# A change to a kernel

A Trainium2 kernel in Tile for eight cores. Each change is traced through the code before it is run; then its result is given, and at the end why.

## The inputs

From the reference program:

~~~python
D_MODEL = 2048
BATCH = 1
SEQ = 256
DEPTH = 2
N_MIXERS = 2
N_CONF = (DEPTH + 1) // 2
N_MAMBA = DEPTH // 2
CONF_KERNEL = 31
D_FF = 4 * D_MODEL
MB_EXPAND = 2
D_INNER = MB_EXPAND * D_MODEL
MB_HEADDIM = 64
MB_HEADS = D_INNER // MB_HEADDIM
MB_GROUPS = 8
MB_HPG = MB_HEADS // MB_GROUPS
MB_STATE = 128
MB_CONV = 4
MB_CHUNK = 128
MB_CONV_CH = D_INNER + 2 * MB_GROUPS * MB_STATE
MB_IN_COLS = 2 * D_INNER + 2 * MB_GROUPS * MB_STATE + MB_HEADS
EPS = 1e-6
kernel_name = "hybrid_conformer_conv_mamba2_ssd_adaln"
_drawn_inputs = setup_float32
def setup_float32(seed: int = 0) -> dict:
    key = jax.random.key(0)
    ks = jax.random.split(key, 32)
    f32 = jnp.float32
    def nrm(k, shape, scale):
        return jax.random.normal(k, shape, f32) * scale
    dt0 = jnp.exp(jax.random.uniform(ks[20], (N_MAMBA, MB_HEADS), f32, np.log(1e-3), np.log(1e-1)))
    dt_bias = dt0 + jnp.log(-jnp.expm1(-dt0))
    a_log = jnp.log(jax.random.uniform(ks[21], (N_MAMBA, MB_HEADS), f32, 1.0, 16.0))
    return {
        "x": nrm(ks[0], (BATCH, SEQ, D_MODEL), 1.0),
        "c": nrm(ks[1], (BATCH, D_MODEL), 1.0),
        "w_mod": nrm(ks[2], (DEPTH, D_MODEL, 6 * D_MODEL), 0.5 * D_MODEL ** -0.5),
        "b_mod": nrm(ks[3], (DEPTH, 6 * D_MODEL), 0.02),
        "norm_mix_g": 1.0 + nrm(ks[4], (DEPTH, D_MODEL), 0.02),
        "norm_mlp_g": 1.0 + nrm(ks[5], (DEPTH, D_MODEL), 0.02),
        "final_norm_g": 1.0 + nrm(ks[6], (D_MODEL,), 0.02),
        "cf_w_pw1": nrm(ks[7], (N_CONF, D_MODEL, 2 * D_MODEL), D_MODEL ** -0.5),
        "cf_b_pw1": nrm(ks[8], (N_CONF, 2 * D_MODEL), 0.02),
        "cf_w_dw": nrm(ks[9], (N_CONF, CONF_KERNEL, D_MODEL), CONF_KERNEL ** -0.5),
        "cf_b_dw": nrm(ks[10], (N_CONF, D_MODEL), 0.02),
        "cf_ln_g": 1.0 + nrm(ks[11], (N_CONF, D_MODEL), 0.02),
        "cf_ln_b": nrm(ks[12], (N_CONF, D_MODEL), 0.02),
        "cf_w_pw2": nrm(ks[13], (N_CONF, D_MODEL, D_MODEL), D_MODEL ** -0.5),
        "cf_b_pw2": nrm(ks[14], (N_CONF, D_MODEL), 0.02),
        "mb_w_in": nrm(ks[15], (N_MAMBA, D_MODEL, MB_IN_COLS), D_MODEL ** -0.5),
        "mb_conv_w": nrm(ks[16], (N_MAMBA, MB_CONV, MB_CONV_CH), MB_CONV ** -0.5),
        "mb_conv_b": nrm(ks[17], (N_MAMBA, MB_CONV_CH), 0.02),
        "mb_dt_bias": dt_bias,
        "mb_a_log": a_log,
        "mb_d": 1.0 + nrm(ks[18], (N_MAMBA, MB_HEADS), 0.02),
        "mb_norm_g": 1.0 + nrm(ks[19], (N_MAMBA, D_INNER), 0.02),
        "mb_w_out": nrm(ks[22], (N_MAMBA, D_INNER, D_MODEL), D_INNER ** -0.5),
        "mlp_w1": nrm(ks[23], (DEPTH, D_MODEL, D_FF), D_MODEL ** -0.5),
        "mlp_w2": nrm(ks[24], (DEPTH, D_FF, D_MODEL), D_FF ** -0.5),
    }
def setup_float32(seed=0):
    import zlib
    import numpy as np
    out = dict(_drawn_inputs(seed))
    spreads = {}
    factors = {'norm_mix_g': 6.126,
     'norm_mlp_g': 4.384,
     'final_norm_g': 7.93,
     'cf_b_pw1': 8.0,
     'cf_b_dw': 6.936,
     'cf_ln_g': 8.0,
     'cf_ln_b': 8.0,
     'cf_b_pw2': 8.0,
     'mb_conv_b': 54.687,
     'mb_d': 64.0,
     'mb_norm_g': 64.0}
    for name, (base, spread) in spreads.items():
        noise = np.random.default_rng([zlib.crc32(name.encode()), seed]).standard_normal(out[name].shape)
        drawn = base * np.exp(spread * noise) if base else spread * noise
        out[name] = __import__('jax').numpy.asarray(drawn.astype(out[name].dtype))
    for name, factor in factors.items():
        out[name] = (out[name] * factor).astype(out[name].dtype)
    return out
def setup_inputs():
    return {k: jnp.asarray(v).astype(jnp.bfloat16) for k, v in setup_float32(0).items()}
~~~

## The kernel

This version passes the check below. Parts that the changes do not touch are left out, as marked.

~~~python
from concourse import mybir
import concourse.bass as bass
G8 = [list(range(8))]
AX = ("core_a", "core_b", "hbm")
BF = mybir.dt.bfloat16
F32 = mybir.dt.float32
I32 = mybir.dt.int32
ET = mybir.EngineType
ACT = mybir.ActivationFunctionType
ALU = mybir.AluOpType
EPS = 1e-6
NRING = 12
# ... lines 13 to 32 left out
def kernel(tc, ins, outs):
# ... lines 34 to 45 left out
    ):
        nc.allow_non_contiguous_dma(reason="small vectors").__enter__()
        def mmps(shape, dt=F32):
            return psA.tile(shape, dt, name="mm", tag="mm")
        def smps(shape, dt=F32):
            return psB.tile(shape, dt, name="sm", tag="sm")
# ... lines 52 to 61 left out
        def col_chunk(src, c0, nm):
            w = ring.tile([128, 16, 256], BF, name="w", tag="w")
            v = src.rearrange("(k p) c -> p k c", p=128)
            for q in range(4):
                wdma(w[:, 4 * q:4 * q + 4, :], v[:, 4 * q:4 * q + 4, c0])
            return w
        def row_chunk(src, kt, c0, n, nm):
            w = ring.tile([128, kt, n], BF, name="w", tag="w")
            v = src.rearrange("(k p) c -> p k c", p=128)
            step = kt // 4
            for q in range(4):
                wdma(w[:, q * step:(q + 1) * step, :], v[:, q * step:(q + 1) * step, c0:c0 + n])
            return w
        identb = cp.tile([128, 128], BF, name="identb")
        identf = cp.tile([128, 128], F32, name="identf")
        triu = cp.tile([128, 128], F32, name="triu")
        trilb = cp.tile([128, 128], BF, name="trilb")
        triub = cp.tile([128, 128], BF, name="triub")
        onesf = cp.tile([128, 128], F32, name="onesf")
# ... lines 81 to 87 left out
        VC = cp.tile([6, 768], BF, name="VC")
# ... lines 89 to 116 left out
        trilf = t1p.tile([128, 128], F32, name="trilf")
# ... lines 118 to 130 left out
        def mod_chunk(i, s):
            return col_chunk(wm[i], bass.ds(pid * 256 + s * 2048, 256), f"m{i}{s}")
# ... lines 133 to 145 left out
        w1 = [col_chunk(ins["mlp_w1"][0], slice(256 * q, 256 * q + 256), "w1") for q in range(4)]
        csg = cp.tile([16, 128], F32, name="csg")
        chl = cp.tile([16, 2, 128], BF, name="chl")
        scT = cp.tile([128, 16, 2], BF, name="scT")
# ... lines 150 to 153 left out
        pt = smps([128, 2, 16], BF)
        for j in range(2):
            nc.tensor.transpose(pt[:, j, :], chl[:, j, :], identb[0:16, 0:16])
        nc.vector.tensor_copy(scT[:], pt[:].rearrange("p j k -> p k j"))
        def columns(V, rows, n, name):
            pt_ = smps([128, n, rows + rows % 2], BF)
            for j in range(n):
                nc.tensor.transpose(pt_[:, j, 0:rows], V[:, 128 * j:128 * j + 128], identb[0:rows, 0:rows])
            cl = cp.tile([128, n, rows], F32, name=name)
# ... lines 163 to 165 left out
        diag = wp.tile([128, 62, 128], BF, name="diag", tag="diag")
        dq = [[], []]
        for a in range(2):
            for j in range(31):
                dq[j % 5 == 4].append(2 * j + a)
        def diags(n, eng):
            for _ in range(min(n, len(dq[eng]))):
                j = dq[eng].pop(0)
                sc_ = dwc[:, j % 2, j // 2:j // 2 + 1]
                if eng:
                    nc.scalar.activation(diag[:, j, :], identb[:], ACT.Copy, scale=sc_)
                else:
                    nc.vector.tensor_scalar(diag[:, j, :], identb[:], sc_, None, ALU.mult)
        mod = [cp.tile([128, 6, 2], F32, name=f"mod{i}") for i in range(2)]
        Gs = cp.tile([128, 4, 2], F32, name="Gs")
        def mod_mm(i, s, w, split=False):
            if split:
                pss = [smps([128, 2]) for _ in range(2)]
                for k in range(16):
                    for a in range(2):
                        nc.tensor.matmul(pss[a][:], lhsT=w[:, k, a * 128:a * 128 + 128], rhs=scT[:, k, :],
                                         start=(k == 0), stop=(k == 15))
                pss = [p_[:] for p_ in pss]
            else:
                ps = smps([128, 2, 2])
                for a in range(2):
                    for k in range(16):
                        nc.tensor.matmul(ps[:, a, :], lhsT=w[:, k, a * 128:a * 128 + 128], rhs=scT[:, k, :],
                                         start=(k == 0), stop=(k == 15))
                pss = [ps[:, a, :] for a in range(2)]
            for a in range(2):
                nc.vector.tensor_scalar(mod[i][:, s, a:a + 1], pss[a][:, 0:1], colsA[:, a, 6 * i + s:6 * i + s + 1], pss[a][:, 1:2],
                                        ALU.add, ALU.add)
            if s in (1, 4):
                g = colsA[:, :, 12 + i] if s == 1 else colsB[:, :, i]
                nc.vector.scalar_tensor_tensor(out=Gs[:, 2 * i + (s == 4), :], in0=mod[i][:, s, :], scalar=1.0, in1=g,
                                               op0=ALU.add, op1=ALU.mult)
        mpay = wp.tile([128, 4], F32, name="mpay")
        mall = wp.tile([128, 8, 4], F32, name="mall")
        sall = [wp.tile([128, 8, 2], F32, name=f"sall{t}") for t in range(2)]
# ... lines 206 to 209 left out
        sq_junk = wp.tile([128, 2048], BF, name="sqj", tag="la0")
        u0 = wp.tile([128, 16, 2, 128], BF, name="u0", tag="u0")
        def x_sq(t):
            ss = tp.tile([128, 2], F32, name="ss")
            for q in range(2):
                nc.scalar.activation(sq_junk[:, 0:1024], xt[:, t, 1024 * q:1024 * q + 1024], ACT.Square, accum_out=ss[:, q:q + 1])
            return ss
        def x_rs(ss):
            rs = tp.tile([128, 1], F32, name="rs")
            nc.vector.tensor_add(rs[:], ss[:, 0:1], ss[:, 1:2])
            nc.vector.tensor_scalar(rs[:], rs[:], 1.0 / 2048, EPS, ALU.mult, ALU.add)
            nc.gpsimd.tensor_tensor(rs[:], rs[:], mhalf[:], ALU.pow)
            return rs
        def x_xn(t, rs):
            xn = wp.tile([128, 2048], BF, name=f"xn{t}", tag=f"xn{t}")
            nc.vector.tensor_scalar(xn[:], xt[:, t, :], rs[:], None, ALU.mult)
            return xn
        def x_tr(t, xn):
            for q in range(2):
                px = mmps([128, 8, 128], BF)
                for j in range(8):
                    nc.tensor.transpose(px[:, j, :], xn[:, (8 * q + j) * 128:(8 * q + j + 1) * 128], identb[:])
                if q == 0:
                    nc.vector.tensor_copy(u0[:, 8 * q:8 * q + 8, t, :], px[:])
                else:
                    nc.scalar.copy(u0[:, 8 * q:8 * q + 8, t, :], px[:])
# ... lines 236 to 240 left out
        mod_mm(0, 1, w_sc, True)
# ... lines 242 to 245 left out
        mod_mm(0, 0, w_sh, True)
# ... lines 247 to 251 left out
        def u0_apply(t, lo, hi):
            for kt in range(lo, hi):
                R, a = kt // 2, kt % 2
                if kt % 3 == 2:
                    nc.scalar.activation(u0[:, kt, t], u0[:, kt, t], ACT.Identity, scale=mall[:, R, a:a + 1], bias=mall[:, R, 2 + a:3 + a])
                else:
                    nc.vector.tensor_scalar(u0[:, kt, t], u0[:, kt, t], mall[:, R, a:a + 1], mall[:, R, 2 + a:3 + a], ALU.mult, ALU.add)
# ... lines 259 to 263 left out
        la = [wp.tile([128, 8, 2, 128], BF, name=f"la{t}", tag=f"la{t}") for t in range(2)]
        c_la = [opn(f"l{t}", [la[t][:]]) for t in range(2)]
        gt_ = wp.tile([128, 2, 8, 2, 132], BF, name="gath", tag="xt")
# ... lines 267 to 269 left out
        for t in range(2):
            rt_ = wp.tile([128, 2, 8, 128], BF, name=f"recv{t}", tag=f"xn{t}")
            recvs.append([rt_[:, a] for a in range(2)])
        c_x = [opn("x0", recvs[0], 2), None]
        dtb = cp.tile([128, 8], BF, name="dtb")
        alog = cp.tile([128, 8], BF, name="alog")
        dsk = cp.tile([128, 4], BF, name="dsk")
        fg = cp.tile([128, 256], BF, name="fg")
        nc.gpsimd.memset(VC[:], 0.0)
        nc.gpsimd.dma_start(out=dtb[:], in_=ins["mb_dt_bias"][:, :].to_broadcast([128, 8]))
        nc.gpsimd.dma_start(out=alog[:], in_=ins["mb_a_log"][:, :].to_broadcast([128, 8]))
        dv = ins["mb_d"][:, :].rearrange("o (a s) -> o s a", s=2)
        for s in range(2):
            nc.gpsimd.dma_start(out=dsk[64 * s:64 * s + 64, :], in_=dv[:, s, :].to_broadcast([64, 4]))
        nc.gpsimd.dma_start(out=fg[:], in_=ins["final_norm_g"][:].unsqueeze(0).to_broadcast([128, 256]))
        cw, cb = ins["mb_conv_w"][0], ins["mb_conv_b"]
        nc.gpsimd.dma_start(out=VC[0:4, 0:512], in_=cw[:, bass.ds(pid * 512, 512)])
        nc.gpsimd.dma_start(out=VC[4:5, 0:512], in_=cb[:, bass.ds(pid * 512, 512)])
        nc.gpsimd.dma_start(out=VC[5:6, 0:512], in_=ins["mb_norm_g"][:, :])
        for j in range(2):
            nc.gpsimd.dma_start(out=VC[0:4, 512 + 128 * j:640 + 128 * j], in_=cw[:, bass.ds(pid * 128 + 4096 + 1024 * j, 128)])
# ... lines 291 to 296 stand in the diff
            w = wg if half else wa
            pvs[t][half] = mmps([128, 2, 128])
            for m in range(2):
                for k in range(16):
                    nc.tensor.matmul(pvs[t][half][:, m, :], lhsT=w[:, k, m * 128:m * 128 + 128], rhs=u0[:, k, t, :],
                                     start=(k == 0), stop=(k == 15))
                if hook and m == 0:
                    hook()
            if half == 1:
                for m in range(2):
                    sg = tp.tile([128, 128], F32, name="sg")
                    nc.scalar.activation(sg[:], pvs[t][1][:, m, :], ACT.Sigmoid, bias=colsA[:, m, 15:16])
                    nc.vector.scalar_tensor_tensor(out=vb[m][:, 30 + 128 * t:158 + 128 * t], in0=pvs[t][0][:, m, :],
                                                   scalar=colsA[:, m, 14:15], in1=sg[:], op0=ALU.add, op1=ALU.mult)
        def x_res(t):
            ph = smps([128, 2, 128], BF)
            for a in range(2):
                nc.tensor.transpose(ph[:, a, :], xl[:, t, a * 128:(a + 1) * 128], identb[:])
            nc.scalar.copy(hT[t][0][:], ph[:])
        def rowdiag(cols_, n, scale):
            dg = tp.tile([128, n, 128], F32, name=f"dg{n}")
            for j in range(n):
                nc.vector.tensor_scalar(dg[:, j, :], identf[:], cols_[:, j:j + 1], scale, ALU.mult, ALU.mult)
            return dg
        def rowmm(dg, n):
            pb = smps([128, n, 128])
            nc.tensor.matmul(pb[:], lhsT=onesf[:], rhs=dg[:], start=True, stop=True)
            return pb
        def rowbc(cols_, n, tag, scale=1.0, pool=None):
            pb = rowmm(rowdiag(cols_, n, scale), n)
            rb = (pool or tp).tile([128, n, 128], F32, name=f"rb{n}{tag}")
            nc.vector.tensor_copy(rb[:], pb[:])
            return rb
        spay = [wp.tile([128, 2], F32, name=f"spay{t}") for t in range(2)]
        lpay = [wp.tile([128, 2, 128], BF, name=f"lpay{t}") for t in range(2)]
        ys, ybs = [], []
        for t in range(2):
            ys.append(wp.tile([128, 2, 128], F32, name=f"y{t}", tag=f"y{t}"))
            ybs.append(wp.tile([128, 2, 2, 128], BF, name=f"yb{t}", tag=f"yb{t}"))
        def dwconv_mm(t, a):
            pc = mmps([128, 128])
# ... lines 338 to 341 left out
        def dwconv_post(t, a, pc):
            nc.vector.tensor_scalar(ys[t][:, a, :], pc[:], colsB[:, a, 2:3], None, ALU.add)
            nc.scalar.activation(ybs[t][:, 1, a], pc[:], ACT.Square, bias=colsB[:, a, 2:3])
# ... lines 345 to 347 left out
        def ln_stats(t):
            pst = smps([128, 2])
# ... lines 350 to 352 left out
            nc.vector.tensor_scalar(spay[t][:], pst[:], 1.0 / 2048, None, ALU.mult)
            inc = c_st[t].remote_dma_broadcast_einops(sall[t][:], spay[t][:], remote_sem=c_st[t].sems[0], repeat="R p f -> S p R f")
            c_st[t].wait_inc(c_st[t].sems[0], inc, acquire=[sall[t][:]])
        def ln_p1(t, hook=None):
            st = tp.tile([128, 2], F32, name="st")
            nc.vector.tensor_reduce(st[:], sall[t][:].rearrange("p r f -> p f r"), mybir.AxisListType.X, ALU.add)
            va = tp.tile([128, 1], F32, name="va")
            nc.vector.tensor_scalar(va[:], st[:, 0:1], st[:, 0:1], st[:, 1:2], ALU.mult, ALU.subtract)
            nc.vector.tensor_scalar(va[:], va[:], -1.0, EPS, ALU.mult, ALU.add)
            rr = tp.tile([128, 2], F32, name="rr")
# ... lines 363 to 365 left out
        def ln_p2(t, c, dg):
            rb = rowmm(dg, 2)
            yn = t1p.tile([128, 2, 128], F32, name="yn")
            nc.vector.tensor_mul(yn[:], ys[t][:], rb[:, 0:1, :].broadcast_to([128, 2, 128]))
            nc.vector.tensor_sub(yn[:], yn[:], rb[:, 1:2, :].broadcast_to([128, 2, 128]))
            for a in range(2):
                nc.scalar.activation(lpay[t][:, a, :], yn[:, a, :], ACT.Silu, scale=colsB[:, a, 3:4], bias=colsB[:, a, 4:5])
            inc = c.remote_dma_broadcast_einops(la[t][:], lpay[t][:], remote_sem=c.sems[0], repeat="R p a f -> S p R a f")
            c.wait_inc(c.sems[0], inc, acquire=[la[t][:]])
        def send_a(t, h, i, which, a):
            if a == 0:
                nc.vector.tensor_copy(pays[t][:, :, 128:129], mod[i][:, 0 if which == 0 else 3, :].unsqueeze(2))
            nc.vector.tensor_scalar(pays[t][:, a, 0:128], h[:, a, :], Gs[:, 2 * i + which, a:a + 1], None, ALU.mult)
            nc.scalar.activation(hs[t][:, a, :], h[:, a, :], ACT.Square)
        def send_b(t, c):
            pay = pays[t]
            pst = smps([128, 1])
# ... lines 383 to 388 left out
        hs = [wp.tile([128, 2, 128], BF, name=f"hs{t}") for t in range(2)]
# ... lines 390 to 393 left out
        def norm_r1(t, nm):
            st = tp.tile([128, 1], F32, name="st1")
            nc.vector.tensor_reduce(st[:], gath[t][:, :, 0, 130:132], mybir.AxisListType.XY, ALU.add)
            ms = tp.tile([128, 1], F32, name="ms")
            nc.vector.tensor_scalar(ms[:], st[:], 1.0 / 2048, EPS, ALU.mult, ALU.add)
            rc = wp.tile([128, 1], F32, name=f"rc{t}_{nm}")
            rsqrt(rc[:], ms[:])
            return rc, rowdiag(rc, 1, 1.0 / 16)
        def norm_r2(t, dg):
            pb = rowmm(dg, 1)
            rb = wp.tile([128, 1, 128], F32, name=f"rb1h{t}")
            nc.vector.tensor_copy(rb[:], pb[:])
            return rb
        pb2 = cp.tile([128, 2], F32, name="pb2")
        hb = [wp.tile([128, 2, 128], F32, name=f"hb{t}") for t in range(2)]
        def pw2(t):
            pm = [mmps([128, 128]) for m in range(2)]
            for m in range(2):
# ... lines 412 to 414 left out
                nc.vector.scalar_tensor_tensor(out=hT[t][1][:, m, :], in0=pm[m][:], scalar=mod[0][:, 2, m:m + 1], in1=hb[t][:, m, :],
                                               op0=ALU.mult, op1=ALU.add)
# ... lines 417 to 433 left out
        warm = cp.tile([1, 8], F32, name="warm")
        dgA = ln_p1(0, lambda: dwconv_post(1, 1, pcB))
        nc.scalar.activation(warm[:], onesf[0:1, 0:8], ACT.Silu)
        ln_stats(1)
        ln_p2(0, c_la[0], dgA)
        mod_mm(0, 2, w_g1)
        nc.vector.tensor_mul(pb2[:], colsB[:, :, 5], mod[0][:, 2, :])
        for t in range(2):
            for a in range(2):
                nc.vector.tensor_scalar(hb[t][:, a, :], hT[t][0][:, a, :], pb2[:, a:a + 1], None, ALU.add)
        mod_mm(0, 4, w_m4)
        dgB = ln_p1(1)
        mod_mm(0, 3, w_m3)
# ... lines 447 to 449 left out
        c_x[1] = opn("x1", recvs[1], 2)
        parts = [None, None]
        def mk_parts(t):
            pt_ = wp.tile([128, 2, 8, 128], BF, name=f"part{t}", tag=f"la{t}")
            parts[t] = [pt_[:, a] for a in range(2)]
        def evac_norm(t, ps, n, rb):
            tm = tp.tile([128, 2, 128], F32, name="tm")
            sc = tp.tile([128, 2], F32, name="shc")
            nc.vector.tensor_copy(sc[:, 0:n], ps[:, 0:n, 128])
            nc.vector.tensor_mul(tm[:, 0:n, :], ps[:, 0:n, 0:128], rb[:].broadcast_to([128, n, 128]))
# ... lines 460 to 464 left out
        hid = [wp.tile([128, 8, 128], BF, name=f"hid{t}") for t in range(2)]
        def mlp1(t, w1, nm, ev=None):
            def evac(q):
                tm, sc = evac_norm(t, pss[q], 2, rb)
                r_ = tp.tile([128, 2, 128], F32, name="rl")
                for j in range(2):
                    nc.scalar.activation(r_[:, j, :], tm[:, j, :], ACT.Relu, bias=sc[:, j:j + 1])
                nc.scalar.activation(hid[t][:, 2 * q:2 * q + 2, :], r_[:], ACT.Square)
            pss = []
            for q in range(4):
                ps = mmps([128, 2, 129])
                for j in range(2):
                    mm_k16(ps[:, j, :], w1[q], j, gath[t])
                pss.append(ps)
                if q == 0:
                    _, dg = norm_r1(t, nm)
                if q == 1:
                    rb = norm_r2(t, dg)
                    evac(0)
                if q:
                    evac(q)
                for f in (ev or {}).get(q, ()):
                    f()
        def a2a(t, a, c):
            inc = c.remote_dma_broadcast_einops(recvs[t][a], parts[t][a], remote_sem=c.sems[a], rearrange="R p S f -> S p R f")
            c.wait_inc(c.sems[a], inc, acquire=[recvs[t][a]])
        def evac_part(t, a, q, ps):
            if q == 0:
                nc.vector.tensor_copy(parts[t][a][:, 4 * q:4 * q + 4, :], ps[:])
            else:
                nc.scalar.copy(parts[t][a][:, 4 * q:4 * q + 4, :], ps[:])
        def mlp2(t, a, w2, c, hook=None):
            for q in range(2):
                ps = mmps([128, 4, 128])
                for j in range(4):
                    S = 4 * q + j
                    for k in range(8):
                        c0 = (S % 2) * 256 + a * 128
                        nc.tensor.matmul(ps[:, j, :], lhsT=w2[S // 2][:, k, c0:c0 + 128], rhs=hid[t][:, k, :],
                                         start=(k == 0), stop=(k == 7))
                evac_part(t, a, q, ps)
                if hook:
                    hook()
            a2a(t, a, c)
        def reduce_(t, a):
            rd = tp.tile([128, 128], F32, name=f"rd{a}")
            nc.vector.tensor_reduce(rd[:], recvs[t][a].rearrange("p r f -> p f r"), mybir.AxisListType.X, ALU.add)
            return rd
        def residual(t, a, hin, hout, g):
            rd = reduce_(t, a)
            nc.vector.scalar_tensor_tensor(out=hout[:, a, :], in0=rd[:], scalar=g[:, a:a + 1], in1=hin[:, a, :],
                                           op0=ALU.mult, op1=ALU.add)
        w_05 = mod_chunk(0, 5)
        w2 = [row_chunk(ins["mlp_w2"][0], 8, 512 * q, 512, "w2") for q in range(4)]
        w_11 = mod_chunk(1, 1)
        w_10 = mod_chunk(1, 0)
        w_12 = mod_chunk(1, 2)
        mk_parts(0)
        mk_parts(1)
        mlp1(0, w1, "0")
        c_g[0] = opn("g0", [gath[0]])
        colsC = columns(VC, 6, 6, "colsC")
        diagm = wp.tile([128, 24, 128], BF, name="diagm", tag="u0")
        dmq = list(range(24))
        def mk_diagm():
            for j in range(6):
                k = dmq.pop(0)
                if j % 2:
                    nc.scalar.activation(diagm[:, k, :], identb[:], ACT.Copy, scale=colsC[:, k // 4, k % 4:k % 4 + 1])
                else:
                    nc.vector.tensor_scalar(diagm[:, k, :], identb[:], colsC[:, k // 4, k % 4:k % 4 + 1], None, ALU.mult)
        mod_mm(0, 5, w_05)
        mlp2(0, 0, w2, c_x[0], mk_diagm)
        mlp2(0, 1, w2, c_x[0], mk_diagm)
        mod_mm(1, 1, w_11)
        g20, g11 = mod[0][:, 5, :], mod[1][:, 2, :]
        def resid(t, a, v, g, i, which):
            def f():
                residual(t, a, hT[t][v], hT[t][v + 1], g)
                send_a(t, hT[t][v + 1], i, which, a)
            return f
        def send(t, x=True):
            def f():
                send_b(t, c_g[t])
# ... lines 549 to 559 stand in the diff
        wBC = ring.tile([128, 16, 256], BF, name="w", tag="w")
        wiv = wi.rearrange("(k p) c -> p k c", p=128)
        for b in range(2):
            for q in range(2):
                wdma(wBC[:, 8 * q:8 * q + 8, 128 * b:128 * b + 128], wiv[:, 8 * q:8 * q + 8, bass.ds(pid * 128 + 8192 + 1024 * b, 128)])
        wX = [col_chunk(wi, bass.ds(pid * 512 + 4096 + 256 * q, 256), "wx") for q in range(2)]
        wZ = [col_chunk(wi, bass.ds(pid * 512 + 256 * q, 256), "wz") for q in range(2)]
        MB = wp.tile([128, 62, 128], BF, name="MB", tag="diag")
        mbf = MB[:].rearrange("p a b -> p (a b)")
        mo = 0
        def carve(*shape):
            nonlocal mo
            n = 1
            for d in shape:
                n *= d
            v = mbf[:, mo:mo + n]
            mo += n
            if len(shape) == 2:
                return v.rearrange("p (a b) -> p a b", a=shape[0])
            return v
        xbc = carve(6, 259)
        mo += 2
        nc.vector.memset(xbc[:, :, 0:3], 0.0)
        Abc = cp.tile([128, 8], F32, name="Abc")
        nc.scalar.activation(Abc[:], alog[:], ACT.Exp)
        nc.vector.tensor_scalar(Abc[:], Abc[:], -1.0, None, ALU.mult)
        dskf = cp.tile([128, 4], F32, name="dskf")
        nc.vector.tensor_copy(dskf[:], dsk[:])
        xc = [carve(6, 128) for t in range(2)]
# ... lines 589 to 602 stand in the diff
            for k in range(16):
                nc.tensor.matmul(pd[:, 0, :], lhsT=g[:, k // 2, k % 2, 0:128], rhs=wdt[:, k, :], start=(k == 0), stop=(k == 15))
            for k in range(16):
                nc.tensor.matmul(pd[:, 1, :], lhsT=g[:, k // 2, k % 2, 128:129].broadcast_to([128, 128]), rhs=wdt[:, k, :],
                                 start=(k == 0), stop=(k == 15))
            return pd
        rbs = [None, None]
        def dt_post(t, pd, rc):
            db = tp.tile([128, 8], F32, name="db")
            nc.vector.tensor_add(db[:], pd[:, 1, :], dtb[:])
            dr = tp.tile([128, 8], F32, name="dr")
            nc.vector.tensor_scalar(dr[:], pd[:, 0, :], rc[:], 1.0 / 16, ALU.mult, ALU.mult)
            nc.vector.tensor_add(dr[:], dr[:], db[:])
            na = tp.tile([128, 8], F32, name="na")
            nc.vector.tensor_scalar(na[:], dr[:], -1.0, None, ALU.mult)
            nc.vector.tensor_tensor(na[:], na[:], dr[:], ALU.min)
            nc.scalar.activation(na[:], na[:], ACT.Exp)
            nc.scalar.activation(na[:], na[:], ACT.Ln, bias=1.0)
            nc.vector.scalar_tensor_tensor(out=dts[t][:], in0=dr[:], scalar=0.0, in1=na[:], op0=ALU.max, op1=ALU.add)
            da = tp.tile([128, 8], F32, name="da")
# ... lines 623 to 628 stand in the diff
                mm_k16(ps[:, j, :], w, j, gath[t])
            return ps
        def xbc_post(t, m0, ps):
            tm, sc = evac_norm(t, ps, 2, rbs[t])
            for j in range(2):
                nc.scalar.activation(xbc[:, m0 + j, 3 + 128 * t:131 + 128 * t], tm[:, j, :], ACT.Identity, bias=sc[:, j:j + 1])
        def w_conv(t, m0):
            pc = mmps([128, 2, 128])
            for j in range(2):
                for tap in range(4):
                    nc.tensor.matmul(pc[:, j, :], lhsT=diagm[:, 4 * (m0 + j) + tap, :],
                                     rhs=xbc[:, m0 + j, 128 * t + tap:128 * t + tap + 128], start=(tap == 0), stop=(tap == 3))
            for j in range(2):
                nc.scalar.activation(xc[t][:, m0 + j, :], pc[:, j, :], ACT.Silu, bias=colsC[:, m0 + j, 4:5])
        def z_post(t, q, ps):
# ... lines 644 to 714 stand in the diff
                nc.tensor.matmul(pst[:], lhsT=ysqs[t][:, a, :], rhs=onesb[:], start=(a == 0), stop=(a == 3))
            ms = tp.tile([128, 1], F32, name="msm")
            nc.vector.tensor_scalar(ms[:], pst[:], 1.0 / 512, EPS, ALU.mult, ALU.add)
            rc = tp.tile([128, 1], F32, name="rcm")
            rsqrt(rc[:], ms[:])
            return rowdiag(rc, 1, 1.0 / 16)
        def ssd_rb(dg):
            pb = rowmm(dg, 1)
# ... lines 723 to 729 stand in the diff
                    S = 4 * q + j
                    for k in range(4):
# ... lines 732 to 750 stand in the diff
        resid(1, 1, 1, g20, 1, 0)()
        pZ0 = w_main(0, wZ[0])
# ... lines 753 to 801 stand in the diff
        def mk_g2b():
            mod_mm(1, 5, w_15)
            g2d = t1p.tile([128, 2, 128], F32, name="dg2")
            for a in range(2):
                nc.vector.tensor_scalar(g2d[:, a, :], identf[:], mod[1][:, 5, a:a + 1], None, ALU.mult)
            pg2 = smps([128, 2, 128])
            nc.tensor.matmul(pg2[:], lhsT=onesf[:], rhs=g2d[:], start=True, stop=True)
            nc.scalar.copy(g2b[:], pg2[:])
        def mk_htok(t):
            ph = smps([128, 2, 128])
            for a in range(2):
                nc.tensor.transpose(ph[:, a, :], hT[t][3][:, a, :], identf[:])
            nc.scalar.copy(htok[t][:], ph[:])
        ov = out[0].rearrange("(t p) d -> t p d", p=128)
        fpay = [wp.tile([128, 260], BF, name=f"fpay{t}") for t in range(2)]
        fa_ = wp.tile([128, 2, 8, 260], BF, name="fall", tag="u0")
        fall = [fa_[:, t] for t in range(2)]
        for t in range(2):
            nc.vector.memset(fpay[t][:, 256:260], 0.0)
        def mlp2f(t, a, c):
            for q in range(2):
                ps = mmps([128, 4, 128])
                for cc_ in range(2):
                    for k in range(8):
                        nc.tensor.matmul(ps[:, 2 * cc_:2 * cc_ + 2, :], lhsT=hid[t][:, k, :],
                                         rhs=w2b[2 * q + cc_][:, k, :].rearrange("p (s f) -> p s f", s=2)[:, :, a * 128:a * 128 + 128],
                                         start=(k == 0), stop=(k == 7))
                evac_part(t, a, q, ps)
            a2a(t, a, c)
        hfs = [wp.tile([128, 2, 128], F32, name=f"hf{t}", tag=f"y{t}") for t in range(2)]
        sqs = [wp.tile([128, 2], F32, name=f"sqf{t}") for t in range(2)]
        def fin_a(t, a):
# ... lines 834 to 837 left out
            jk = tp.tile([128, 128], BF, name="jk")
            nc.scalar.activation(jk[:], hf[:, a, :], ACT.Square, accum_out=sqs[t][:, a:a + 1])
            nc.vector.tensor_mul(fpay[t][:, a * 128:a * 128 + 128], hf[:, a, :], fg[:, a * 128:a * 128 + 128])
        def fin_send(t, c):
            sq1 = tp.tile([128, 1], F32, name="sqs")
# ... lines 843 to 847 left out
        def fin_out(t):
            st = tp.tile([128, 1], F32, name="stf")
            nc.vector.tensor_reduce(st[:], fall[t][:, :, 256:258], mybir.AxisListType.XY, ALU.add)
            rc = tp.tile([128, 1], F32, name="rcf")
            nc.vector.tensor_scalar(rc[:], st[:], 1.0 / 2048, EPS, ALU.mult, ALU.add)
            nc.gpsimd.tensor_tensor(rc[:], rc[:], mhalf[:], ALU.pow)
            ot = ring.tile([128, 8, 256], BF, name=f"ot{t}", tag="w")
            nc.vector.tensor_scalar(ot[:], fall[t][:, :, 0:256], rc[:], None, ALU.mult)
# ... lines 856 to 859 left out
        mlp1(0, w1b, "1", {2: [resid(1, 0, 2, g11, 1, 1)], 3: [resid(1, 1, 2, g11, 1, 1)]})
        send(1)()
        mk_cf()
        mk_g2b()
        mlp2f(0, 0, c_x[0])
        mk_htok(0)
        mlp2f(0, 1, c_x[0])
        mk_htok(1)
        mlp1(1, w1b, "1", {1: [lambda: fin_a(0, 0)], 2: [lambda: fin_a(0, 1), lambda: fin_send(0, c_f[0])]})
        c_f[1] = opn("g1", [fall[1]])
        mlp2f(1, 0, c_x[1])
        fin_out(0)
        mlp2f(1, 1, c_x[1])
# ... lines 873 to 876 left out
~~~

## The check

Each version is built for the chip and then run in the instruction-level simulator with its race detector on. The run must end, and the outputs must be finite and agree with the reference within bounds. A version can fail by a data race, a semaphore race, a deadlock, NaN or inf, wrong values, a read of memory that it has not written, or a refusal by the build. The simulator fills memory that was never written with NaN and refuses most reads of bytes that still belong to an earlier tile. Tile gives a tile its slot at its first write; tiles of one tag take their slots in the order in which the code first writes them, while other ready work may be reordered; a deadlock over slots is found when the kernel is built.

## Change 1, to the kernel above

~~~diff
--- before.py
+++ after.py
@@ -291,6 +291,8 @@
             nc.gpsimd.dma_start(out=VC[4:5, 512 + 128 * j:640 + 128 * j], in_=cb[:, bass.ds(pid * 128 + 4096 + 1024 * j, 128)])
         nc.gpsimd.tensor_copy(triub[:], triu[:])
         nc.gpsimd.tensor_copy(trilb[:], trilf[:])
+        maskneg = cp.tile([128, 128], BF, name="maskneg")
+        nc.gpsimd.tensor_scalar(maskneg[:], trilf[:], -1e30, None, ALU.mult)
         hT = [[wp.tile([128, 2, 128], F32, name=f"hT{t}_{v}", tag=f"hT{t}_{v % 2}") for v in range(4)] for t in range(2)]
         pvs = [[None, None], [None, None]]
         def pw1(t, half, hook=None):
@@ -549,11 +551,10 @@
                 c_x[t] = opn(f"x{t}", recvs[t], 2)
             return f
         mod_mm(1, 0, w_10)
-        mlp1(1, w1, "0", {1: [resid(0, 0, 1, g20, 1, 0)], 2: [resid(0, 1, 1, g20, 1, 0)], 3: [send(0)]})
+        mlp1(1, w1, "0", {1: [resid(0, 0, 1, g20, 1, 0)], 2: [resid(0, 1, 1, g20, 1, 0)]})
+        mod_mm(1, 2, w_12)
+        send(0)()
         c_g[1] = opn("g1", [gath[1]])
-        mod_mm(1, 2, w_12)
-        mlp2(1, 0, w2, c_x[1])
-        mlp2(1, 1, w2, c_x[1])
         wi = ins["mb_w_in"][0]
         wdt = cp.tile([128, 16, 8], BF, name="wdt")
         wdma(wdt[:], wi.rearrange("(k p) c -> p k c", p=128)[:, :, bass.ds(pid * 8 + 10240, 8)])
@@ -589,14 +590,9 @@
         zs = [carve(4, 128) for t in range(2)]
         xdt = [carve(8, 64) for t in range(2)]
         scr = [carve(8, 128) for t in range(2)]
+        xde = wp.tile([128, 8, 64], BF, name="xde")
         dts = [wp.tile([128, 8], F32, name=f"dt{t}") for t in range(2)]
         dA = [wp.tile([128, 2, 8], BF, name=f"dA{t}") for t in range(2)]
-        state_bias = wp.tile([128, 8], F32, name="stb")
-        wout = [row_chunk(ins["mb_w_out"][0], 4, 1024 * q, 1024, "wo") for q in range(2)]
-        w_14 = mod_chunk(1, 4)
-        w_13 = mod_chunk(1, 3)
-        w1b = [col_chunk(ins["mlp_w1"][1], slice(256 * q, 256 * q + 256), "w1") for q in range(4)]
-        w_15 = mod_chunk(1, 5)
         def w_dt(t):
             g = gath[t]
             pd = smps([128, 2, 8])
@@ -623,6 +619,7 @@
             nc.vector.tensor_mul(da[:], dts[t][:], Abc[:])
             nc.vector.tensor_copy(dA[t][:, 0, :], da[:])
             nc.vector.tensor_sub(dA[t][:, 1, :], da[:], dA[t][:, 0, :])
+            nc.vector.tensor_scalar(ndA[t][:], dA[t][:], -1.0, None, ALU.mult)
         def w_main(t, w):
             ps = mmps([128, 2, 129])
             for j in range(2):
@@ -644,71 +641,87 @@
             tm, sc = evac_norm(t, ps, 2, rbs[t])
             for j in range(2):
                 nc.scalar.activation(zs[t][:, 2 * q + j, :], tm[:, j, :], ACT.Silu, bias=sc[:, j:j + 1])
-        acs = [wp.tile([128, 8], F32, name=f"acs{t}") for t in range(2)]
-        def ssd_cum(t):
-            pa = smps([128, 2, 8])
-            for j in range(2):
-                nc.tensor.matmul(pa[:, 0, :], lhsT=triub[:], rhs=dA[t][:, j, :], start=(j == 0), stop=(j == 1))
-            if t == 0:
-                for j in range(2):
-                    nc.tensor.matmul(pa[:, 1, :], lhsT=trilb[:], rhs=dA[t][:, j, :], start=(j == 0), stop=(j == 1))
-                nc.vector.tensor_copy(state_bias[:], pa[:, 1, :])
-            nc.vector.tensor_copy(acs[t][:], pa[:, 0, :])
+        ndA = [wp.tile([128, 2, 8], BF, name=f"ndA{t}") for t in range(2)]
+        est = wp.tile([128, 8], F32, name="est")
+        diagD = wp.tile([128, 4, 128], BF, name="diagD")
+        for a in range(4):
+            nc.gpsimd.tensor_scalar(diagD[:, a, :], identb[:], dskf[:, a:a + 1], None, ALU.mult)
         def ssd_x(t):
             px = smps([128, 4, 128], BF)
             for a in range(4):
                 nc.tensor.transpose(px[:, a, :], xc[t][:, a, :], identb[:])
             nc.vector.tensor_mul(xdt[t], px[:].rearrange("p a (s f) -> p (a s) f", s=2),
                                  dts[t][:].unsqueeze(2).broadcast_to([128, 8, 64]))
-        def ssd_scores(t):
-            cbm = []
-            for s in range(t + 1):
-                pcb = smps([128, 128])
-                nc.tensor.matmul(pcb[:], lhsT=xc[s][:, 4, :], rhs=xc[t][:, 5, :], start=True, stop=True)
-                cm = tp.tile([128, 128], BF, name=f"cb{s}")
-                if s == t:
-                    nc.vector.tensor_mul(cm[:], pcb[:], triu[:])
-                else:
-                    nc.scalar.copy(cm[:], pcb[:])
-                cbm.append(cm)
+        def ssd_end():
+            pa = smps([128, 8])
+            for j in range(2):
+                nc.tensor.matmul(pa[:], lhsT=trilb[:], rhs=dA[0][:, j, :], start=(j == 0), stop=(j == 1))
+            return pa
+        def ssd_mm(t):
+            pcb = smps([128, 128])
+            nc.tensor.matmul(pcb[:], lhsT=xc[t][:, 4, :], rhs=xc[t][:, 5, :], start=True, stop=True)
+            pbs = []
             for hh in range(2):
                 pbc = mmps([128, 4, 128])
+                nc.tensor.matmul(pbc[:], lhsT=identb[:], rhs=maskneg[:].unsqueeze(1).broadcast_to([128, 4, 128]), start=True, stop=False)
+                for j in range(2):
+                    nc.tensor.matmul(pbc[:], lhsT=triub[:], rhs=ndA[t][:, j, 4 * hh:4 * hh + 4].unsqueeze(2).broadcast_to([128, 4, 128]),
+                                     start=False, stop=False)
                 for q in range(4):
                     h = 4 * hh + q
                     for j in range(2):
                         nc.tensor.matmul(pbc[:, q, :], lhsT=dA[t][:, j, h:h + 1].broadcast_to([128, 128]), rhs=triub[:],
-                                         start=(j == 0), stop=(j == 1))
-                for s in range(t, -1, -1):
-                    ex = tp.tile([128, 4, 128], BF, name="ex")
-                    if s == t:
-                        sg = tp.tile([128, 4, 128], F32, name="seg")
-                        for q in range(4):
-                            h = 4 * hh + q
-                            nc.vector.tensor_scalar(sg[:, q, :], pbc[:, q, :], acs[t][:, h:h + 1], 0.0, ALU.subtract, ALU.min)
-                        nc.scalar.activation(ex[:], sg[:], ACT.Exp)
-                    else:
-                        for q in range(4):
-                            h = 4 * hh + q
-                            nc.scalar.activation(ex[:, q, :], pbc[:, q, :], ACT.Exp, bias=state_bias[:, h:h + 1])
-                    nc.vector.tensor_mul(scr[s][:, 4 * hh:4 * hh + 4, :], ex[:], cbm[s][:].unsqueeze(1).broadcast_to([128, 4, 128]))
+                                         start=False, stop=(q == 3 and j == 1))
+                pbs.append(pbc)
+            return pcb, pbs
+        def ssd_exp(t, pp):
+            pcb, pbs = pp
+            cm = tp.tile([128, 128], BF, name="cb")
+            nc.vector.tensor_copy(cm[:], pcb[:])
+            for hh in range(2):
+                ex = tp.tile([128, 4, 128], BF, name="ex")
+                nc.scalar.activation(ex[:], pbs[hh][:], ACT.Exp)
+                nc.vector.tensor_mul(scr[t][:, 4 * hh:4 * hh + 4, :], ex[:], cm[:].unsqueeze(1).broadcast_to([128, 4, 128]))
+        yoff = wp.tile([128, 4, 128], BF, name="yoff")
+        def ssd_off_mm():
+            pcb = smps([128, 128])
+            nc.tensor.matmul(pcb[:], lhsT=xc[0][:, 4, :], rhs=xc[1][:, 5, :], start=True, stop=True)
+            cb = tp.tile([128, 128], BF, name="cb01")
+            nc.vector.tensor_copy(cb[:], pcb[:])
+            prow = mmps([128, 4, 128])
+            for h in range(8):
+                for j in range(2):
+                    nc.tensor.matmul(prow[64 * (h % 2):64 * (h % 2) + 64, h // 2, :], lhsT=dA[1][:, j, h:h + 1].broadcast_to([128, 64]),
+                                     rhs=triub[:], start=(j == 0), stop=(j == 1))
+            er = t1p.tile([128, 4, 128], F32, name="er")
+            nc.scalar.activation(er[:], prow[:], ACT.Exp)
+            return cb, er
+        def ssd_off(cb, er):
+            po = mmps([128, 4, 128])
+            for a in range(4):
+                nc.tensor.matmul(po[:, a, :], lhsT=xde[:].rearrange("p h f -> p (h f)")[:, 128 * a:128 * a + 128], rhs=cb[:], start=True, stop=True)
+            nc.vector.tensor_mul(yoff[:], po[:], er[:])
         yns = [wp.tile([128, 4, 128], BF, name=f"ynm{t}") for t in range(2)]
         ysqs = [t1p.tile([128, 4, 128], BF, name="ysq") for t in range(2)]
         def ssd_y(t):
             py = mmps([128, 4, 128])
-            for h in range(8):
-                for s in range(t + 1):
-                    nc.tensor.matmul(py[64 * (h % 2):64 * (h % 2) + 64, h // 2, :], lhsT=xdt[s][:, h, :], rhs=scr[s][:, h, :],
-                                     start=(s == 0), stop=(s == t))
+            if t:
+                nc.tensor.matmul(py[:], lhsT=identb[:], rhs=yoff[:], start=True, stop=False)
+            for a in range(4):
+                nc.tensor.matmul(py[:, a, :], lhsT=diagD[:, a, :], rhs=xc[t][:, a, :], start=(t == 0), stop=False)
+                for h in (2 * a, 2 * a + 1):
+                    nc.tensor.matmul(py[64 * (h % 2):64 * (h % 2) + 64, a, :], lhsT=xdt[t][:, h, :], rhs=scr[t][:, h, :],
+                                     start=False, stop=(t == 0 or a == 3))
+            return py
+        def ssd_gate(t, py):
             yg = t1p.tile([128, 4, 128], F32, name="t1")
+            nc.vector.tensor_mul(yg[:], py[:], zs[t])
+            nc.scalar.activation(ysqs[t][:], yg[:], ACT.Square)
             for a in range(4):
-                nc.vector.scalar_tensor_tensor(out=yg[:, a, :], in0=xc[t][:, a, :], scalar=dskf[:, a:a + 1], in1=py[:, a, :],
-                                               op0=ALU.mult, op1=ALU.add)
-            return yg
-        def ssd_gate(t, yg):
-            nc.vector.tensor_mul(yg[:], yg[:], zs[t])
-            for a in range(4):
-                nc.scalar.activation(yns[t][:, a, :], yg[:, a, :], ACT.Copy, scale=colsC[:, a, 5:6])
-            nc.scalar.activation(ysqs[t][:], yg[:], ACT.Square)
+                if a < 2:
+                    nc.vector.tensor_scalar(yns[t][:, a, :], yg[:, a, :], colsC[:, a, 5:6], None, ALU.mult)
+                else:
+                    nc.scalar.activation(yns[t][:, a, :], yg[:, a, :], ACT.Copy, scale=colsC[:, a, 5:6])
         def ssd_norm(t):
             pst = smps([128, 1])
             for a in range(4):
@@ -723,7 +736,8 @@
             rb = tp.tile([128, 1, 128], F32, name="rb1m")
             nc.vector.tensor_copy(rb[:], pb[:])
             return rb
-        def w_out(t, a, c, rb):
+        def w_out_mm(t, a):
+            pss = []
             for q in range(2):
                 ps = mmps([128, 4, 128])
                 for j in range(4):
@@ -732,19 +746,34 @@
                         c0 = (S % 4) * 256 + a * 128
                         nc.tensor.matmul(ps[:, j, :], lhsT=wout[S // 4][:, k, c0:c0 + 128], rhs=yns[t][:, k, :],
                                          start=(k == 0), stop=(k == 3))
-                nc.vector.tensor_mul(parts[t][a][:, 4 * q:4 * q + 4, :], ps[:], rb[:].broadcast_to([128, 4, 128]))
-            a2a(t, a, c)
+                pss.append(ps)
+            return pss
+        def w_out_ev(t, a, pss, rb):
+            for q in range(2):
+                nc.vector.tensor_mul(parts[t][a][:, 4 * q:4 * q + 4, :], pss[q][:], rb[:].broadcast_to([128, 4, 128]))
+            a2a(t, a, c_x[t])
+        def warmup(f):
+            nc.scalar.activation(warm[:], onesf[0:1, 0:8], f)
+        mlp2(1, 0, w2, c_x[1])
         pd = w_dt(0)
         rc, dg = norm_r1(0, "m")
-        pBC = w_main(0, wBC)
+        mlp2(1, 1, w2, c_x[1])
         rbs[0] = norm_r2(0, dg)
         dt_post(0, pd, rc)
+        wout = [row_chunk(ins["mb_w_out"][0], 4, 1024 * q, 1024, "wo") for q in range(2)]
+        w_14 = mod_chunk(1, 4)
+        w_13 = mod_chunk(1, 3)
+        w1b = [col_chunk(ins["mlp_w1"][1], slice(256 * q, 256 * q + 256), "w1") for q in range(4)]
+        w_15 = mod_chunk(1, 5)
+        pBC = w_main(0, wBC)
         xbc_post(0, 4, pBC)
+        pa = ssd_end()
+        nc.scalar.activation(est[:], pa[:], ACT.Exp)
+        warmup(ACT.Silu)
         pX0 = w_main(0, wX[0])
+        resid(1, 0, 1, g20, 1, 0)()
         w_conv(0, 4)
-        ssd_cum(0)
         xbc_post(0, 0, pX0)
-        resid(1, 0, 1, g20, 1, 0)()
         pX1 = w_main(0, wX[1])
         w_conv(0, 0)
         xbc_post(0, 2, pX1)
@@ -753,49 +782,58 @@
         w_conv(0, 2)
         send(1)()
         z_post(0, 0, pZ0)
-        ssd_scores(0)
         pZ1 = w_main(0, wZ[1])
         ssd_x(0)
+        nc.vector.tensor_mul(xde[:], xdt[0], est[:].unsqueeze(2).broadcast_to([128, 8, 64]))
         z_post(0, 1, pZ1)
+        pp = ssd_mm(0)
+        ssd_exp(0, pp)
         c_g[0] = opn("g0", [gath[0]])
         mod_mm(1, 4, w_14)
         pd = w_dt(1)
-        yg = ssd_y(0)
         rc, dg = norm_r1(1, "m")
         pBC = w_main(1, wBC)
-        ssd_gate(0, yg)
         rbs[1] = norm_r2(1, dg)
         dt_post(1, pd, rc)
+        warmup(ACT.Silu)
+        py = ssd_y(0)
         xbc_post(1, 4, pBC)
+        ssd_gate(0, py)
         pX0 = w_main(1, wX[0])
         dgm = ssd_norm(0)
         w_conv(1, 4)
-        ssd_cum(1)
         xbc_post(1, 0, pX0)
         pX1 = w_main(1, wX[1])
-        rbm = ssd_rb(dgm)
         w_conv(1, 0)
         xbc_post(1, 2, pX1)
-        w_out(0, 0, c_x[0], rbm)
-        w_out(0, 1, c_x[0], rbm)
+        po0 = w_out_mm(0, 0)
+        rbm = ssd_rb(dgm)
+        w_out_ev(0, 0, po0, rbm)
         w_conv(1, 2)
-        ssd_scores(1)
+        po1 = w_out_mm(0, 1)
+        w_out_ev(0, 1, po1, rbm)
+        pp = ssd_mm(1)
+        ssd_exp(1, pp)
+        ssd_x(1)
+        cb01, er = ssd_off_mm()
         pZ0 = w_main(1, wZ[0])
-        ssd_x(1)
+        ssd_off(cb01, er)
         z_post(1, 0, pZ0)
+        mod_mm(1, 3, w_13)
+        resid(0, 0, 2, g11, 1, 1)()
         pZ1 = w_main(1, wZ[1])
-        mod_mm(1, 3, w_13)
-        yg = ssd_y(1)
+        py = ssd_y(1)
         z_post(1, 1, pZ1)
-        ssd_gate(1, yg)
-        resid(0, 0, 2, g11, 1, 1)()
+        ssd_gate(1, py)
         resid(0, 1, 2, g11, 1, 1)()
+        dgm = ssd_norm(1)
         send(0)()
-        dgm = ssd_norm(1)
         c_g[1] = opn("g1", [gath[1]])
+        po0 = w_out_mm(1, 0)
         rbm = ssd_rb(dgm)
-        w_out(1, 0, c_x[1], rbm)
-        w_out(1, 1, c_x[1], rbm)
+        w_out_ev(1, 0, po0, rbm)
+        po1 = w_out_mm(1, 1)
+        w_out_ev(1, 1, po1, rbm)
         w2b = [row_chunk(ins["mlp_w2"][1], 8, 512 * q, 512, "w2") for q in range(4)]
         g2b = wp.tile([128, 2, 128], F32, name="g2b")
         htok = [wp.tile([128, 2, 128], F32, name=f"htok{t}", tag=f"yb{t}") for t in range(2)]
~~~

### Trace

1. The hunks, in order.
 - `maskneg` is added (bf16, from `trilf`).
 - `send(0)` leaves the `mlp1(1)` hooks and runs after `mod_mm(1, 2, w_12)`. `mlp2(1, *)` moves down.
 - `xde` is added and `state_bias` removed. `wout`, `w_14`, `w_13`, `w1b`, `w_15` are allocated later (ring tag "w").
 - `dt_post` also writes `ndA`.
 - The SSD block is rewritten: `est`, `diagD`, `yoff`, `er`, `ssd_end`, `ssd_mm`, `ssd_exp`, `ssd_off*`, `ssd_y`, `ssd_gate`.
 - `w_out` splits into `w_out_mm` and `w_out_ev`; `warmup` is new.
 - The main schedule is reordered.

2. New names. `ndA` is bound after `def dt_post`, but the first call `dt_post(0, pd, rc)` stands below that binding. `warm` and `onesf` exist earlier. `dskf` is filled before the `diagD` loop. `dsk` is bf16, so `dskf` holds bf16 values and `diagD` in bf16 loses nothing.

3. Does the mask have the right triangle? The old `state_bias[m]` was `trilb` contracted with dA and served as the decay from m to the chunk end, so `trilb[k,m]` is 1 only for k > m; `trilb` is a copy of `trilf`. `maskneg[s,t]` is therefore -1e30 for s > t and zero otherwise, with the diagonal open. `cm` no longer multiplies by `triu`, and the mask supplies the same zeros.

4. `ssd_mm`, one `hh`. `pbc` is [128,4,128] fp32, 2 KiB, one bank. The first matmul has `start=True` over all 512 columns and 128 partitions, so every bit is cleared and set once.
 - `triub` against `ndA` broadcast gives -cum_s in all 128 columns of a head, added twice (high and low parts).
 - Then for q=0..3, j=0..1, `dA` broadcast against `triub` adds cum_t with `start=False`.
 - The last, q=3 and j=1, has `stop=True`. No second `start` falls in the bank.
 For s<=t the sum is cum_t - cum_s, at most 0 up to rounding; above the mask it is about -1e30 and Exp yields 0. The identity product meets only 0 times -1e30, which is finite. No NaN source appears.

5. `ssd_y(0)`: for a=0 the `diagD` matmul starts, clearing all bits of the bank and setting 128 columns. Heads 0 and 1 add on partitions 0-63 and 64-127. For a=1 the start clears bits again. Does that destroy a=0? The Trainium skill's PSUM page says such a flag clears bits and not data, and a=0 has received all its adds, so its sum stands. a=3 goes likewise.

6. `ssd_y(1)`: the identity on `yoff` starts all 512 columns; `start=(t == 0)` is False afterwards, so `diagD` and the heads only add. `stop` comes at a=3 for both halves. Sum: off-chunk, D term and diagonal chunk, each once.

7. Off-chunk term. `xde` = `xdt[0]` times `est`, with `est` = exp(sum over k>s of dA[0]). `po[:, a]` has rows (head parity, f) for heads 2a and 2a+1: sum over s of xde times B0·C1. `prow` row 64*(h%2)+f, block h//2, holds cum1_t for head h, the same layout. In `prow`, h=2 starts on partitions 0-63 after h=0 has finished both j, so clearing its bits costs nothing. The product equals the old exp(cum1_t + state_bias) form.
 Writers precede readers: `est` after `ssd_end`, `xde` after `ssd_x(0)`, `yoff` before `ssd_y(1)`.

8. Operand legality. `ssd_off` reads `po` (PSUM) with `er` (SBUF); `ssd_gate` reads `py` with `zs`; `w_out_ev` reads `pss[q]` with `rb`. Each VectorE instruction has one PSUM tensor input. GpSimd touches only `trilf`, `maskneg`, `identb`, `dskf`, `diagD`, all in SBUF. All start at partition 0. Every matmul output is at most 512 columns.

9. Ring slots, NRING 12. Counting from `w_05`=0: w2 are 1-4, w_11, w_10, w_12 are 5-7, wBC 8, wX 9-10, wZ 11-12, wout 13-14, w_14 15, w_13 16, w1b 17-20, w_15 21.
 Does the late `mlp2(1)` starve anything? Index 0 is freed by `mod_mm(0, 5)`. Index 16 needs a slot of w2, last read in `mlp2(1, 1)`, which stands above `wout` and needs none of 13-16. Indices 17-19 need slots of w2 too. Index 20 needs w_14, last read in `mod_mm(1, 4, w_14)`; index 21 needs wBC, last read in `w_main(1, wBC)`. Those readers need only 13-16 before them. No cycle.

10. PSUM slots. Most "mm" tiles held at once in the new order: `pBC` with `py`, two in `po0`, two `pbs`, `pZ0` with `po`, `pX0` with a `w_conv` tile: two. `mlp1` already holds two at q=1. In "sm", `pd` and the `norm_r2` bank make two; the split `mod_mm` also holds two. The pool sizes are in left-out lines.

11. Exchanges. `send(0)` comes after `resid(0, 0, 1...)` and `resid(0, 1, 1...)` in the hooks, and still before `w_dt(0)`, which reads `gath[0]`. `c_g[1]` opens after `mlp1(1)` has read `gath[1]`. `mlp2(1, 0/1)` use the earlier `c_x[1]`; `resid(1, 0, 1)` and `resid(1, 1, 1)` read `recvs[1]` after both, then `send(1)` reopens it. `w_out_ev` picks `c_x[t]` at call time: for t=0 the one opened by the first `send(0)`, for t=1 the one from `send(1)`. `c_g[0]` reopens after `w_main(0, wZ[1])`, the last read of `gath[0]`. All cores run one order, so none waits on a send below its wait.

12. Modulation. `resid(0, 0, 2, g11, 1, 1)` moved up: it needs `mod[1][:, 2]` (written after `mlp1(1)`), `Gs[:, 3]` from `mod_mm(1, 4)`, and `mod[1][:, 3]` from `mod_mm(1, 3, w_13)`, one line above. Its `recvs[0][0]` comes from `w_out_ev(0, 0)`, earlier.

13. Temporaries. `dgm` is read by `ssd_rb` with no other `rowdiag(…, 1)` between. `cb01` and `er` live until `ssd_off`. `ysqs[1]` is first written after `ssd_norm(0)` read `ysqs[0]`. `z_post(1, 1)` precedes `ssd_gate(1)`. SBUF growth, about 6 KB, is largely offset by the dropped `seg`, `cb0`/`cb1` and `acs`; the total cannot be formed.

14. Weighing. No fault was followed to a failure. The riskiest access is the per-block start in `ssd_y(0)`, closed by `start=(t == 0)` coming only after the previous block's heads have added. Next is the late `mlp2(1)` against the ring, closed by `wout` being allocated below it. The forecast is a pass, with pool sizes and space as the remaining doubt.

Verdict before the run: it passes the check (chance of passing: 84 in 100).

### Result

The version passed the check.

## Why change 1 passed

A near version read memory that it had not written, or went out of bounds:

~~~text
concourse.bass_interp.WorkerFailure: Worker process crashed during simulation: 1 (exit code 1), 2 (exit code 1), 3 (exit code 1), 4 (exit code 1), 5 (exit code 1), 6 (exit code 1), 7 (exit code 1), 8 (exit code 1)
Worker 1 raised RuntimeError: Attempt to read data for sbuf tensor mod1_253 (id: 45) accessed memory that's uninitialized
(The other workers' errors are in this exception's `raised`, and on stderr.)
~~~

From that version to this one:

~~~diff
--- before.py
+++ after.py
@@ -820,4 +820,5 @@
         ssd_off(cb01, er)
         z_post(1, 0, pZ0)
+        mod_mm(1, 3, w_13)
         resid(0, 0, 2, g11, 1, 1)()
         pZ1 = w_main(1, wZ[1])
@@ -825,5 +826,4 @@
         z_post(1, 1, pZ1)
         ssd_gate(1, py)
-        mod_mm(1, 3, w_13)
         resid(0, 1, 2, g11, 1, 1)()
         dgm = ssd_norm(1)
~~~

The place most easily broken is the early `resid(0, 0, 2, g11, 1, 1)()`, moved above `pZ1 = w_main(1, wZ[1])`. Its `send_a` with `a == 0` executes `nc.vector.tensor_copy(pays[t][:, :, 128:129], mod[i][:, 0 if which == 0 else 3, :].unsqueeze(2))`, here a read of `mod[1][:, 3, :]`. The only writer of that column pair is `mod_mm(1, 3, w_13)`, and this version issues it on the line directly above.

The near version differs only in that line: there `mod_mm(1, 3, w_13)` follows `ssd_gate(1, py)`, after the copy. Tile derives dependences from program order, so the later write could only wait for the read. The run reported `sbuf tensor mod1_253` as uninitialized. The message names no instruction. The diff settles the reader: in SBUF `mod_mm(1, 3, w_13)` writes only `mod[1][:, 3, :]`, and of the calls between its two places only this `resid` reads `mod[1]`. It does so through the copy and through `g11`, `mod[1][:, 2, :]`, which `mod_mm(1, 2, w_12)` had already written, so the copy made the unwritten read.

The rewritten PSUM groups hold too. In `ssd_y(0)` each `start` clears bits and not data, by the skill's PSUM page, and the earlier blocks have finished adding.

On a chip. No chip run of this version is shown, and a pass in the simulator leaves that open.

The trace in hindsight. The forecast was right. Step 12 decided it: it lists the three modulation inputs of the moved `resid` and finds `mod[1][:, 3]` written "one line above", which is exactly the line the near version had misplaced. Step 14 ranks another access as riskiest, yet that one closes as stated. 

Ring indices 0 to 21 against 12 slots, the single `start` per bank in `ssd_mm`, and the roughly 6 KB of growth recount correctly. Step 3 inferred the triangle of `trilf`, whose writer is left out; step 10 lacked pool sizes; steps 11 and 13 lacked part of `send_b` and the pool depths. The pass settles those doubts for the build and the simulator only.

To carry over. When a reordering moves a call that runs through nested helpers, list every tile column the helpers read, including those read only for one argument value such as `a == 0`, and find each one's writer above the new position.
